# A change to a kernel

A Trainium2 kernel in raw Bass. Each change is traced through the code before it is run; then its result is given, and at the end why.

## The inputs

From the reference program:

~~~python
D_MODEL = 1024
BATCH = 1
SEQ = 256
DEPTH = 1
N_META = 16
BLOCK = 128
LEAD_PAD = BLOCK - N_META
SB_HEAD_DIM = 64
SB_WIDTH = D_MODEL // 2
SB_HEADS = SB_WIDTH // SB_HEAD_DIM
HG_HEAD_DIM = 128
HG_WIDTH = D_MODEL - SB_WIDTH
HG_HEADS = HG_WIDTH // HG_HEAD_DIM
MIX_WIDTH = SB_WIDTH + HG_WIDTH
IN_SPLITS = [SB_WIDTH, SB_WIDTH, SB_WIDTH, HG_WIDTH, HG_WIDTH, HG_WIDTH, HG_WIDTH]
IN_PROJ_WIDTH = sum(IN_SPLITS)
N_GROUPS = 4
EXPERTS_PER_GROUP = 8
N_EXPERTS = N_GROUPS * EXPERTS_PER_GROUP
TOP_K_IN_GROUP = 2
EXPERT_FF = D_MODEL // 2
MOE_BLOCK = 128
EPS = 1e-6
DEPTH_2 = 2
N_MEM = 256
HEAD_DIM = 64
MAIN_W = 3 * D_MODEL // 4
N_HEADS = MAIN_W // HEAD_DIM
MEM_HEADS = 4
MEM_W = D_MODEL - MAIN_W
MEM_HEAD_DIM = MEM_W // MEM_HEADS
MIX_W = MAIN_W + MEM_W
NSA_KV_HEADS = 1
NSA_KV_W = NSA_KV_HEADS * HEAD_DIM
CMP_LEN = 32
CMP_STRIDE = 16
CMP_HIDDEN = 4 * HEAD_DIM
SLC_BLOCK = 64
SLC_TOPK = 16
WINDOW = 512
NSA_Q_CHUNK = 64
FORCE_SCORE = 1.0e4
MOBA_BLOCK = 256
def setup_inputs(seed=0):
    out = dict(first_inputs(seed))
    for name, value in second_inputs(seed + 1).items():
        if name != "x":
            out[name + "_2"] = value
    return out
def setup_inputs(seed=0):
    import zlib
    import numpy as np
    out = dict(_drawn_inputs(seed))
    spreads = {}
    factors = {'hg_gain': 3.282,
     'g_ffn': 2.777,
     'b_router_group': 7.214,
     'b_router_expert': 6.059,
     'g_final': 2.701,
     'a_cmp_pe_k_2': 8.0,
     'a_cmp_w1_k_2': 3.085,
     'a_cmp_w2_k_2': 3.262,
     'a_cmp_pe_v_2': 6.098,
     'a_w_mem_kv_2': 2.828,
     'b_w_mem_kv_2': 2.88,
     'ffn_conv_b_2': 8.0}
    for name, (base, spread) in spreads.items():
        noise = np.random.default_rng([zlib.crc32(name.encode()), seed]).standard_normal(out[name].shape)
        drawn = base * np.exp(spread * noise) if base else spread * noise
        out[name] = jnp.asarray(drawn.astype(out[name].dtype))
    for name, factor in factors.items():
        out[name] = (out[name] * factor).astype(out[name].dtype)
    return out
~~~

## The kernel

This version passes the check below. Parts that the changes do not touch are left out, as marked.

~~~python
from contextlib import ExitStack
import concourse.bass as bass
import numpy as np
from concourse import mybir
F32 = mybir.dt.float32
BF16 = mybir.dt.bfloat16
U8 = mybir.dt.uint8
I32 = mybir.dt.int32
ALU = mybir.AluOpType
ACT = mybir.ActivationFunctionType
AX = mybir.AxisListType
P = 128
T = 256
TB = T // P
D = 1024
KT = D // P
META = 16
S1 = META + T
UNIT = 4096
RING = 6
HALF = 512
SB_HEADS, SB_D = 8, 64
HG_HEADS = 4
GROUPS, PER_GROUP = 4, 8
EXPERTS = GROUPS * PER_GROUP
# ... lines 26 to 28 left out
MEM = 256
# ... lines 30 to 32 left out
N_CMP = (T - CMP_LEN) // CMP_STRIDE + 1
CMP_PAD = 16
BUCKETS, MAX_DIST = 32, 128
D_FF = 2816
# ... lines 37 to 39 left out
DUO = 2 * SLOTS
DUOS = EXPERTS // 2
DUO_UNITS = ("gate", "up", "gate", "up", "down", "down")
# ... lines 43 to 48 left out
SCRATCH = 5
LOGITS = 4
# ... lines 51 to 60 left out
def bucket_table():
    def rows(dist):
# ... lines 63 to 68 left out
        out[bucket, np.arange(len(dist))] = dist >= 0
        out[BUCKETS] = dist < 0
# ... lines 71 to 82 stand in the diff
            order.extend([(f"ffn_in{layer}", j), (f"ffn_in{layer}", j + 1), (f"ffn_out{layer}", j // 2)])
        order.extend([(f"ffn_in{layer}", STEPS_F - 1), (f"ffn_out{layer}", STEPS_F // 2)])
# ... lines 85 to 88 left out
class Jobs:
    def __init__(self, banks):
        self.jobs, self.at, self.banks = [], {}, banks
    def add(self, name, engine, n):
        self.at[name] = len(self.jobs)
        self.jobs += [engine] * n
    def add_part(self, name, i, engine):
        self.at[name, i] = len(self.jobs)
        self.jobs.append(engine)
    def number(self, name, i=0):
        return self.at[name, i] if (name, i) in self.at else self.at[name] + i
    def bank(self, name, i=0):
# ... lines 101 to 104 left out
def first_block_order():
    return [("pack1", 0), ("dist", 0), ("dist", 1), ("hgq", 0), ("hgq", 1), ("kmT", 0), ("k1T", 0),
            ("sbq", 0), ("level", 0), ("sbq", 1), ("level", 1), ("sbk", 0), ("level", 2), ("sbk", 1), ("level", 3),
# ... lines 108 to 121 stand in the diff
    j.add("aT", "V", KT)
    j.add("hgf", "A", 4)
    for what, i in first_block_order():
# ... lines 125 to 128 left out
    for i in range(16 + 2):
        if i < 16:
            j.add(f"z{i}", "V", 1)
        if i >= 2:
            j.add(f"wT{i - 2}", "A", 1)
        for what, part in beside(i):
# ... lines 135 to 165 stand in the diff
    for layer in range(2):
        for pair in range(PAIRS):
# ... lines 168 to 175 left out
def build(nc, x, meta_tokens, lb_logits, g_mix, w_in, sb_gain, hg_gain, w_out, g_ffn, w_router_group,
# ... lines 177 to 181 left out
    units, first_unit = ring_units()
    jobs = plan_jobs()
    att = attention_units()
    with ExitStack() as ctx:
        def sb(name, shape, dt=F32):
            return ctx.enter_context(nc.sbuf_tensor(name, shape, dt))
        def sem(name):
            return ctx.enter_context(nc.semaphore(name))
        bank = [ctx.enter_context(nc.psum_tensor(f"bank{i}", [P, HALF], F32)) for i in range(8)]
        ring = sb("ring", [P, RING, UNIT])
        X = sb("X", [P, TB, D])
        R = sb("R", [P, TB, D])
        XT = sb("XT", [P, KT, S1])
        rowvec = sb("rowvec", [P, 2, D])
        km = [sb(f"km{i}", [P, 2, MEM]) for i in range(2)]
        vm = [sb(f"vm{i}", [P, 2, MEM]) for i in range(2)]
# ... lines 198 to 207 left out
        bias36 = sb("bias36", [P, 36])
        gains = sb("gains", [P, KT])
        w_router = sb("w_router", [P, KT, 36])
# ... lines 211 to 235 left out
        hgi = take(3 * HALF, 3, HALF)
        hgg = take(2 * HALF, 2, HALF)
# ... lines 238 to 248 left out
        scratch = ring[:, SCRATCH, :]
# ... lines 250 to 256 left out
        memT = ring[:, mem_slot, TB * D:TB * D + KT * MEM].rearrange("p (k t) -> p k t", t=MEM)
# ... lines 258 to 279 left out
        gated = take(TB * 4 * DUO, TB, 4 * DUO)
# ... lines 281 to 304 left out
        landed = [sem(f"landed{i}") for i in range(RING)]
        in_x, in_mem, in_small, in_dist = sem("in_x"), sem("in_mem"), sem("in_small"), sem("in_dist")
# ... lines 307 to 314 left out
        job_done = sem("job_done")
        emptied_a, emptied_v = sem("emptied_a"), sem("emptied_v")
# ... lines 317 to 324 left out
        wT_used = sem("wT_used")
        router_arg, router_exp = sem("router_arg"), sem("router_exp")
        moe = {k: sem(f"moe_{k}") for k in ("picks", "gathered", "taken", "gate_up", "silu", "hidden", "turned",
# ... lines 328 to 334 stand in the diff
            phase_sems[ph] = {k: sem(f"{ph}_{k}") for k in ("tile", "act", "hidden", "used", "first")}
        act2 = {ph: sem(f"{ph}_gelu") for ph in ("ffn0", "ffn1")}
        mulp = {ph: sem(f"{ph}_mul") for ph in ("ffn0", "ffn1")}
        rowvec_in = sem("rowvec_in")
        ln_done, normed = sem("ln_done"), sem("normed")
        mask_ready = sem("mask_ready")
        conv1 = {ph: sem(f"{ph}_conv1") for ph in ("ffn0", "ffn1")}
# ... lines 342 to 358 left out
        def use_count(n):
            return sum(arrivals(m) for m in range(n % RING, n + 1, RING))
        emptied = {"A": emptied_a, "V": emptied_v}
        def to_fill(pe, name, i=0):
            n = jobs.number(name, i)
            if n >= jobs.banks:
                engine, count = jobs.emptied(n - jobs.banks)
                pe.wait_ge(emptied[engine], count)
            return bank[n % jobs.banks]
        def filled(engine, name, i=0):
            n = jobs.number(name, i)
            engine.wait_ge(job_done, n + 1)
            return bank[n % jobs.banks]
        def wait_emptied(engine, name, i=0):
            who, count = jobs.emptied(jobs.number(name, i))
            engine.wait_ge(emptied[who], count)
# ... lines 375 to 398 left out
        def sm(at, n):
            return small[:, at:at + n]
# ... lines 401 to 406 left out
        def _(sp):
# ... lines 408 to 419 left out
                "b_out": lambda c: kmaj(b_w_out_2[0, :, c * HALF:(c + 1) * HALF]),
# ... lines 421 to 427 stand in the diff
                last_job["w_in", c] = job
            for c, job in ((0, ("a_q", 1)), (1, ("a_kv", 1)), (2, ("a_qm", 0))):
# ... lines 430 to 434 left out
            for c in range(2):
                for w in ("a_out", "b_out"):
                    last_job[w, c] = (w, 2 + c)
# ... lines 438 to 445 stand in the diff
                    sp.wait_ge(job_done, jobs.number(*last_job[what, c]) + 1)
                elif what[:-1] in ("gate", "up"):
                    sp.wait_ge(moe["gate_up"], 2 * c + int(what[-1]) + 1)
                elif what[:-1] == "down":
                    sp.wait_ge(moe["down"], 2 * c + int(what[-1]) + 1)
# ... lines 451 to 454 left out
            def load(n):
# ... lines 456 to 480 left out
            def expert_half(what, half, n, pair):
                src = experts[what][0].rearrange("e (p k) n -> p e (k n)", p=P)[:, pair, half * (UNIT // 2):(half + 1) * (UNIT // 2)]
                return ring[:, n % RING, :].rearrange("p (r m) -> p r m", r=2), src
# ... lines 484 to 497 left out
            sp.dma_start(w_router[:, :, GROUPS:36], by_lane(w_router_expert[0])).then_inc(in_small, 16)
            sp.dma_start(gains[:, :], g_ffn[0].rearrange("(p k) -> p k", p=P)).then_inc(in_small, 16)
            for v, at, n in ((b_router_group, 0, GROUPS), (b_router_expert, GROUPS, EXPERTS)):
                sp.dma_start(bias36[:, at:at + n], bass.AP(tensor=v.tensor, offset=v.offset, ap=[[0, P], [1, n]])).then_inc(in_small, 16)
            for kv, v in enumerate((a_cmp_w2_k_2, a_cmp_w2_v_2)):
                sp.dma_start(w2[:, kv, :, :], kmaj(v[0])).then_inc(in_small, 16)
# ... lines 504 to 511 stand in the diff
                    sp.wait_ge(moe["down" if what == "down" else "gate_up"], i * 2 + (half - 1))
                    dst, src = expert_half(what, half, base + u, bass.ds(i * 2, 2))
                    sp.dma_start(dst, src).then_inc(landed[(base + u) % RING], 16)
# ... lines 515 to 530 stand in the diff
                sp.dma_start(out[0, tb * P:(tb + 1) * P, :], X[:, tb, :]).then_inc(stored, 16)
            sp.wait_ge(stored, 16 * TB)
        @block.tensor
        def _(pe):
            def transposes(name, i, pairs):
# ... lines 536 to 538 left out
                last.then_inc(job_done, 1)
            def product(dst, pairs):
                for k, (lhsT, rhs) in enumerate(pairs):
                    last = pe.matmul(dst, lhsT, rhs, start=k == 0, stop=k == len(pairs) - 1)
                return last
            def to_cols(name, rows, tiles=KT):
# ... lines 545 to 555 stand in the diff
            pe.wait_ge(pool_const, 3)
# ... lines 557 to 573 left out
            def mem_columns(j):
                if j == 0:
                    pe.wait_ge(landed[mem_slot], use_count(w_at["mem", 0]))
                transposes("memT", j, [((P, r * T + tb * P, P), mem_rows[:, tb, (2 * j + r) * P:(2 * j + r + 1) * P])
                                       for r in range(2) for tb in range(TB)])
            def mem_product(name, part):
                if (name, part) == ("mem_a", 0):
# ... lines 581 to 593 stand in the diff
                w = w_in_unit(c)
                b = to_fill(pe, name, i)
                for r in range(1 if wide else 2):
                    m, n, src = (i, S1, slice(0, S1)) if wide else (2 * i + r, T, slice(META, S1))
                    last = product(b[:, r * T:r * T + n], [(w[:, k, m * P:(m + 1) * P], XT[:, k, src]) for k in range(KT)])
                last.then_inc(job_done, 1)
# ... lines 600 to 718 left out
            def block_bias():
                pe.wait_ge(tables_in, 16 * 3)
                b = to_fill(pe, "cbT")
                for tb in range(TB):
                    at = tb * HEADS * CMP_PAD
# ... lines 724 to 729 stand in the diff
                elif what == "s0":
                    meta_state()
                elif what == "s1":
# ... lines 733 to 742 stand in the diff
                    mixed_out(int(what[-1]), i)
                elif what[:-1] == "x2T":
# ... lines 745 to 750 stand in the diff
                if 2 <= i < 18:
# ... lines 752 to 754 left out
                for what, part in beside(i):
# ... lines 756 to 774 stand in the diff
            everyone = ones[:, 0:P]
# ... lines 776 to 783 stand in the diff
            def down(hidden, w, first_block=None):
# ... lines 785 to 797 left out
            base = first_unit["moe"]
            def gather(i):
                for k in range(KT):
                    dst = bank[2 + k // 4][:, (k % 4) * P:(k % 4 + 1) * P]
                    last = product(dst, [(R[:, tb, k * P:(k + 1) * P], quad_pick(tb, i)) for tb in range(TB)])
                return last
# ... lines 804 to 844 left out
            def moe_gate_up(e, half, i, first=False):
                gate_w, up_w = arrived(e, 2 * half, i), arrived(e, 2 * half + 1, i)
                if half == 0:
                    pe.wait_ge(moe["taken"], i * 2 + 2 * (e // 2) + 2)
                    if not first:
                        pe.wait_ge(moe["row"], i * 2 + (e - 1))
                gate_up(e, half, gate_w, up_w).then_inc(moe["gate_up"], 1)
            def moe_turn(e, i):
                pe.wait_ge(moe["gated"], i + (e // 2 + 1))
                pe.wait_ge(moe["hidden"], i * 2 + (e + 1))
                turn(e).then_inc(moe["turned"], 1)
            def moe_down(e, i):
                for half in range(2):
                    w = arrived(e, 4 + half, i)
                    if half == 0:
                        pe.wait_ge(moe["turned_copied"], i * 2 + (e + 1))
                    outputs(e, half, w).then_inc(moe["down"], 1)
            def moe_combine(e, i, start=False):
                pe.wait_ge(moe["row"], i * 2 + (e + 1))
                combine(e, start).then_inc(moe["combined"], 1)
# ... lines 865 to 882 left out
            pe.wait_ge(moe["picks"], 2)
            moe_quad(0, first=True)
# ... lines 885 to 897 stand in the diff
                with pe.Fori(0, more) as p:
                    with pe.Fori(0, DUOS // 2) as i:
                        pe.wait_ge(ov["picks"], p + 1)
                        pe.wait_ge(ov["done"], p * DUOS + i * 2 + 1)
                        gather(i).then_inc(ov["gathered"], 1)
                        pe.wait_ge(ov["taken"], p * (DUOS // 2) + i + 1)
                        for r in range(2):
# ... lines 905 to 907 left out
                            pe.wait_ge(ov["gated"], p * (DUOS // 2) + i + 1)
                            pe.wait_ge(ov["hidden"], p * DUOS + i * 2 + (r + 1))
                            turn(r).then_inc(ov["turned"], 1)
                            pe.wait_ge(ov["turned_copied"], p * DUOS + i * 2 + (r + 1))
                            outputs(r, 0, weights_of(0, 4))
# ... lines 913 to 921 stand in the diff
                def scores(u):
                    _, kind, pair, tb, h = att[u]
                    before = u - 4 if kind == "nsa" else u - 1 if kind == "mem" and att[u - 2][1] == "nsa" else u - 2
                    if before >= mine[0]:
                        pe.wait_ge(at_m, halves_by(before))
                    for seg in range(2):
# ... lines 928 to 933 left out
                        dst = bank[u % 4][:, seg * w:(seg + 1) * w] if kind == "nsa" else bank[2 * (u % 2) + seg][:, 0:w]
# ... lines 935 to 1004 left out
            twice(b, T, a_cols(832, 64)).then_inc(job_done, 1)
            b = to_fill(pe, "a_kv", 1)
            twice(b, 0, a_cols(896, 64))
            twice(b, T, a_cols(1024, 64)).then_inc(job_done, 1)
            b = to_fill(pe, "a_v")
# ... lines 1010 to 1015 stand in the diff
            for j in range(16):
                for kv in range(2):
# ... lines 1018 to 1023 stand in the diff
                rows = slice(32 * kv, 32 * kv + N_CMP)
# ... lines 1025 to 1030 stand in the diff
            for r in range(2):
                product(b[64 * r:64 * r + 64, 0:CMP_PAD], [(w2[:, 0, m, :], hidT[:, m, 0:CMP_PAD]) for m in range(2)])
            for r in range(4):
                last = product(b[32 * r:32 * r + 32, 64:128], [(hidT[:, 2 + m, :], w2[:, 1, m, :]) for m in range(2)])
            last.then_inc(job_done, 1)
            wait_emptied(pe, "cmp_kv")
            for tb in range(TB):
                b = to_fill(pe, "cmp_l", tb)
                for pair in range(PAIRS):
                    last = pe.matmul(b[:, pair * 32:pair * 32 + 32], qT[:, pair, tb * P:(tb + 1) * P],
# ... lines 1041 to 1046 stand in the diff
                for i in range(n):
                    for tb in range(TB):
# ... lines 1049 to 1055 stand in the diff
            rows_from("a_out", [("a_out", 0), ("a_out", 1)], mixT)
            def ffn(layer):
                ph = phase_sems[f"ffn{layer}"]
                base = first_unit[f"ffn{layer}"]
# ... lines 1060 to 1082 left out
                    ffn_up(j + 1, 0)
                    ffn_down(j, 0)
# ... lines 1085 to 1090 stand in the diff
            def kv_cols(at, n):
                return lambda k: wk[at // HALF][:, k, at % HALF:at % HALF + n]
# ... lines 1093 to 1112 left out
        def _(act):
            step = chained(act, act_step)
            def empty(name, i, *moves):
                b = filled(act, name, i)
                for dst, src, func in moves:
                    last = act.activation(dst, src(b), func)
                last.then_inc(emptied_a, 1)
# ... lines 1120 to 1202 left out
            def other(what, i):
                if what == "hgi":
# ... lines 1205 to 1207 left out
                    empty("hgi", i, (hgi[0:n, i, :], lambda b: b[0:n, :], ACT.Copy))
                elif what == "hgg":
# ... lines 1210 to 1220 stand in the diff
                    if (what, i) == ("x2T0", 0):
                        act.wait_ge(in_small, 16 * 7)
# ... lines 1223 to 1237 left out
            for what, part in last_rows():
                if emptier(what, part) == "A":
# ... lines 1240 to 1245 stand in the diff
                        b = filled(act, name, 2 * tb + j)
                        for r in range(4):
                            k = 4 * j + r
                            dst, src = XT[:, k, tb * P:(tb + 1) * P], b[:, r * P:(r + 1) * P]
                            if bias is None:
                                last = act.activation(dst, src, ACT.Copy, scale=gain[:, k:k + 1])
                            else:
# ... lines 1253 to 1258 stand in the diff
            act.activation(sm(240, 2), sm(240, 2), ACT.Exp).then_inc(router_exp, 1)
            def silu(e):
# ... lines 1261 to 1263 left out
            def moe_silu(e, i, first=False):
                act.wait_ge(moe["gate_up"], i * 4 + (2 * e + 2))
                if not first:
                    act.wait_ge(moe["hidden"], i * 2 + (e - 1))
                silu(e).then_inc(moe["silu"], 1)
            def moe_turned(e, i, first=False):
                act.wait_ge(moe["turned"], i * 2 + (e + 1))
                if not first:
                    act.wait_ge(moe["combined"], i * 2 + (e - 1))
                turned(e).then_inc(moe["turned_copied"], 1)
# ... lines 1274 to 1278 left out
            moe_silu(0, 0, first=True)
            moe_turned(0, 0, first=True)
# ... lines 1281 to 1289 stand in the diff
                with act.Fori(0, more) as p:
                    with act.Fori(0, DUOS // 2) as i:
                        for r in range(2):
                            count = p * DUOS + i * 2 + (r + 1)
                            act.wait_ge(ov["up"], count)
# ... lines 1295 to 1306 stand in the diff
            empty_normed("xTa", cols[:, PACK["g_final"][0]:PACK["g_final"][0] + KT], None)
            for j in range(3):
# ... lines 1309 to 1314 left out
            empty("a_kv", 1, (kT[:, 0:2, :], pair, ACT.Copy))
            empty("a_v", 0, (vrow0[:, :, :].rearrange("p b (c n) -> p b c n", c=2),
# ... lines 1317 to 1328 stand in the diff
            for r in range(4):
                last = act.activation(vz[32 * r:32 * r + 32, r, :], b[32 * r:32 * r + 32, 64:128], ACT.Copy)
            last.then_inc(emptied_a, 1)
            act.wait_ge(cmp_e, 1)
            act.activation(sm(340, 12 * 16 + 0), sm(340, 192), ACT.Exp).then_inc(cmp_e, 1)
# ... lines 1334 to 1339 stand in the diff
                mine = [u for u, key in enumerate(att) if key[0] == layer]
# ... lines 1341 to 1403 left out
        def _(dve):
            step = chained(dve, dve_step)
            tt, ts, stt = dve.tensor_tensor, dve.tensor_scalar, dve.scalar_tensor_tensor
            def emptied_self():
                dve.wait_ge(emptied_v, emptied_self.count)
            emptied_self.count = 0
            def count_emptied(instruction):
                emptied_self.count += 1
                instruction.then_inc(emptied_v, 1)
# ... lines 1413 to 1567 left out
            def other(what, i):
                if what == "s1":
                    next_state()
                elif what == "ohg":
# ... lines 1572 to 1577 stand in the diff
            dve.wait_ge(sb_mask, 2)
# ... lines 1579 to 1593 left out
            def columns_last(name, i, columns):
                b = filled(dve, name, i)
                gain, bias = columns
                for r in range(4):
                    k = 4 + r
                    dst, src = XT[:, k, P:2 * P], b[:, r * P:(r + 1) * P]
# ... lines 1600 to 1604 left out
            for what, part in last_rows():
                if emptier(what, part) == "V":
# ... lines 1607 to 1619 stand in the diff
                step(tt(per_tb(scratch), src, wide(best, n), ALU.is_lt))
# ... lines 1621 to 1656 left out
            def picks(experts):
                at = slice(experts.start * SLOTS, experts.stop * SLOTS)
                n = experts.stop - experts.start
                for tb in range(TB):
                    last = tt(pick[:, tb, at].rearrange("p (e s) -> p e s", s=SLOTS),
                              sm(900, SLOTS).unsqueeze(1).broadcast_to([P, n, SLOTS]),
                              pos[:, tb * EXPERTS + experts.start:tb * EXPERTS + experts.stop].unsqueeze(2).broadcast_to([P, n, SLOTS]),
                              ALU.is_equal)
                return last
# ... lines 1666 to 1679 left out
            dve.tensor_copy(extra[:, :], sm(841, 1)).then_inc(moe["extra_known"], 1)
            def take_gathered(j):
                dst = xg[:, :, :].rearrange("p r (k s) -> p k r s", s=DUO)
                for r in range(2):
                    last = tt(dst[:, 4 * j:4 * j + 4, r, :],
                              bank[2 + j][:, :].rearrange("p (k r s) -> p k r s", r=2, s=DUO)[:, :, r, :],
                              gains[:, 4 * j:4 * j + 4].unsqueeze(2).broadcast_to([P, 4, DUO]), ALU.mult)
                return last
# ... lines 1688 to 1691 left out
            def gates_of(i):
                for tb in range(TB):
                    for c in range(2):
                        last = tt(gated[:, tb, :].rearrange("p (r c x s) -> p c r x s", r=2, c=2, x=2)[:, c],
                                  quad_pick(tb, i).rearrange("p (r x s) -> p r x s", r=2, x=2),
                                  weight[:, bass.ds(i * 4 + tb * EXPERTS, 4)].rearrange("p (r x) -> p r x", r=2).unsqueeze(3).broadcast_to([P, 2, 2, SLOTS]),
                                  ALU.mult)
                return last
# ... lines 1700 to 1706 left out
            def moe_hidden(e, i, first=False):
                dve.wait_ge(moe["silu"], i * 2 + (e + 1))
                if not first:
                    dve.wait_ge(moe["turned"], i * 2 + (e - 1))
                hidden(e).then_inc(moe["hidden"], 1)
            def moe_row(e, i, first=False):
                dve.wait_ge(moe["down"], i * 4 + (2 * e + 2))
                if not first:
                    dve.wait_ge(moe["combined"], i * 2 + (e - 1))
                row(e).then_inc(moe["row"], 1)
# ... lines 1717 to 1724 left out
            gates_of(0).then_inc(moe["gated"], 1)
            moe_hidden(0, 0, first=True)
            moe_quad(0, first=True)
            with dve.Fori(1, DUOS // 2 - 1) as i:
# ... lines 1729 to 1739 stand in the diff
                    ts(pos, pos, -float(SLOTS), None, ALU.add).then_inc(ov_places, 1)
                    dve.wait_ge(ov_places, p + 1)
                    picks(slice(0, EXPERTS)).then_inc(ov["picks"], 1)
                    with dve.Fori(0, DUOS // 2) as i:
                        dve.wait_ge(ov["gathered"], p * (DUOS // 2) + i + 1)
# ... lines 1745 to 1748 left out
                        gates_of(i).then_inc(ov["gated"], 1)
                        for r in range(2):
                            count = p * DUOS + i * 2 + (r + 1)
                            dve.wait_ge(ov["silu"], count)
                            hidden(r).then_inc(ov["hidden"], 1)
# ... lines 1754 to 1760 stand in the diff
                    v = X[:, tb, n * HALF:(n + 1) * HALF]
# ... lines 1762 to 1882 left out
                def add(tb, n):
                    b = filled(dve, name, 2 * tb + n)
                    v = X[:, tb, n * HALF:(n + 1) * HALF]
                    count_emptied(stt(v, v, ALPHA, b[:, :], ALU.mult, ALU.add))
                    emptied_self()
                return add
            def add_y(name):
                def add(tb, n):
                    if tb == 0:
                        dve.wait_ge(phase_sems[name]["first"], 1)
                    else:
                        dve.wait_ge(phase_sems[name]["used"], STEPS_F)
                    v = X[:, tb, n * HALF:(n + 1) * HALF]
                    step(stt(v, v, ALPHA, bank[4 + 2 * tb + n][:, :], ALU.mult, ALU.add))
# ... lines 1897 to 2024 left out
~~~

## The check

Each version is built for the chip and then run in the instruction-level simulator with its race detector on. The run must end, and the outputs must be finite and agree with the reference within bounds. A version can fail by a data race, a semaphore race, a deadlock, NaN or inf, wrong values, a read of memory that it has not written, or a refusal by the build. The simulator fills memory that was never written with NaN and refuses most reads of bytes that still belong to an earlier tile.

## Change 1, to the kernel above

~~~diff
--- before.py
+++ after.py
@@ -71,12 +71,12 @@
         return out
     return np.concatenate([rows(T - 1 - np.arange(DIST_REV)), rows(np.arange(DIST_FWD) - FWD_ZERO)], 1)
 def ring_units():
-    order = [("w_in", c) for c in (4, 3, 0, 1, 2)] + [("scratch", 0), ("w_in", 5), ("mem", 0), ("w_in", 6)]
-    order += [("mem_kv_a", 0), ("mem_kv_b", 0), ("scratch", 1), ("w_out", 0), ("mem", 1), ("w_out", 1)]
+    order = [("w_in", c) for c in (4, 3, 0, 1, 2)] + [("scratch", 0), ("w_in", 5), ("w_in", 6), ("w_out", 0), ("w_out", 1)]
     first = {"moe": len(order)}
     order += [(f"{w}{u // 2 % 2 if u < 4 else u % 2}", e) for e in range(DUOS) for u, w in enumerate(DUO_UNITS)]
-    order += [("a_in", c) for c in range(3)] + [("cmp_k", 0), ("cmp_v", 0)]
-    order += [("a_out", c) for c in range(2)]
+    first["second"] = len(order)
+    order += [("mem", 0), ("mem_kv_a", 0), ("a_in", 0), ("a_in", 1), ("a_in", 2), ("cmp_k", 0)]
+    order += [("mem", 1), ("a_out", 0), ("cmp_v", 0), ("mem_kv_b", 0), ("a_out", 1)]
     def ffn(layer):
         first[f"ffn{layer}"] = len(order)
         for j in range(0, STEPS_F - 1, 2):
@@ -108,14 +108,15 @@
             ("sbk", 2), ("level", 4), ("sbk", 3), ("level", 5), ("sbv", 0), ("level", 6), ("sbv", 1), ("level", 7),
             ("sbv", 2)]
 def beside(i):
-    return {0: [("hgi", 0)], 1: [("hgi", 1)], 2: [("hgi", 2)], 3: [("s0", 0), ("s1", 0), ("hgg", 0), ("hgg", 1)],
-            5: [("ohg", 0)], 6: [("memT", j) for j in range(4)], 7: [("ohg", 1)], 8: [("mem_a", 0)], 9: [("mem_a", 1)],
-            13: [("mT0", 0), ("mT0", 1)], 14: [("w_out0", 0)], 15: [("w_out0", 1)]}.get(i, [])
+    return {0: [("hgi", 0)], 2: [("hgi", 1)], 4: [("hgi", 2)], 5: [("s0", 0), ("s1", 0)], 6: [("hgg", 0)], 7: [("ohg", 0)],
+            9: [("hgg", 1)], 10: [("ohg", 1)], 13: [("mT0", 0), ("mT0", 1)], 14: [("w_out0", 0)], 15: [("w_out0", 1)]}.get(i, [])
 def last_rows():
-    return [("x2T0", 0), ("x2T0", 1), ("mem_b", 0), ("mT1", 0), ("mT1", 1), ("w_out1", 0), ("w_out1", 1), ("cbT", 0), ("mem_b", 1),
-            ("x2T1", 0), ("x2T1", 1)]
+    return [("x2T0", 0), ("x2T0", 1), ("mT1", 0), ("mT1", 1), ("router", 0), ("w_out1", 0), ("w_out1", 1), ("cbT", 0),
+            ("x2T1", 0), ("x2T1", 1), ("router", 1)]
+def between(name, tb):
+    return {("xTa", 1): [("mem_a", 1)], ("xTf0", 0): [("mem_b", 2)], ("xTf0", 1): [("mem_b", 3)]}.get((name, tb), [])
 def emptier(what, i):
-    return "V" if what in ("s1", "ohg", "w_out0", "w_out1") or (what, i) == ("x2T1", 1) else "A"
+    return "V" if what in ("s1", "ohg", "w_out0", "w_out1", "router") or (what, i) == ("x2T1", 1) else "A"
 def plan_jobs():
     j = Jobs(4)
     j.add("pack", "A", 1)
@@ -135,31 +136,41 @@
             j.add_part(what, part, emptier(what, part))
     for what, part in last_rows():
         j.add_part(what, part, emptier(what, part))
-    j.add("router", "V", 1)
+    def add_normed(name):
+        for tb in range(TB):
+            j.add_part(name, 2 * tb, "A")
+            if tb == 0:
+                j.add_part(name, 1, "A")
+            else:
+                j.add(name + "_last", "V", 1)
+            for what, part in between(name, tb):
+                j.add_part(what, part, "A")
     j.add("pos", "V", 1)
-    j.add("xTa", "A", 3)
-    j.add("xTa_last", "V", 1)
+    j.add("memT", "A", 4)
+    j.add_part("mem_a", 0, "A")
+    add_normed("xTa")
     j.add("a_q", "A", 3)
     j.add("a_kv", "A", 2)
     j.add("a_v", "A", 1)
+    j.add_part("mem_a", 2, "A")
     j.add("cmp_h", "A", 1)
+    j.add_part("mem_a", 3, "A")
     j.add("cmp_hT", "A", 2)
+    j.add_part("mem_b", 0, "A")
     j.add("cmp_kv", "A", 1)
     j.add("cmp_l", "V", 2)
     j.add("a_qm", "A", 1)
+    j.add_part("mem_b", 1, "A")
     j.add("cmp_pT", "A", 2)
     j.add("a_out", "V", 4)
-    j.add("xTf0", "A", 3)
-    j.add("xTf0_last", "V", 1)
-    j.add("xTb", "A", 3)
-    j.add("xTb_last", "V", 1)
+    add_normed("xTf0")
+    add_normed("xTb")
     j.add("b_k", "A", 3)
     j.add("b_v", "A", 4)
     j.add("b_q", "A", 3)
     j.add("b_qm", "A", 1)
     j.add("b_out", "V", 4)
-    j.add("xTf1", "A", 3)
-    j.add("xTf1_last", "V", 1)
+    add_normed("xTf1")
     return j
 def attention_units():
     units = []
@@ -328,7 +339,7 @@
                                             "turned_copied", "down", "row", "extra_known", "gated", "combined")}
         ov = {k: sem(f"over_{k}") for k in ("picks", "loaded", "gathered", "taken", "up", "silu", "hidden", "turned",
                                             "turned_copied", "down", "row", "gated", "done")}
-        ov_places, ov_through = sem("over_places"), sem("over_through")
+        ov_places, ov_saved, ov_back = sem("over_places"), sem("over_saved"), sem("over_back")
         sums_ready = sem("sums_ready")
         phase_sems = {}
         for ph in ("ffn0", "ffn1"):
@@ -421,7 +432,7 @@
             }
             def slot(n, a, b):
                 return ring[:, n % RING, 0:a * b].rearrange("p (a b) -> p a b", b=b)
-            last_job = {("mem_kv_a", 0): ("mem_a", 1), ("mem_kv_b", 0): ("mem_b", 1), ("mem", 1): ("mem_b", 1),
+            last_job = {("mem_kv_a", 0): ("mem_a", 3), ("mem_kv_b", 0): ("mem_b", 3), ("mem", 1): ("mem_b", 3),
                         ("w_out", 0): ("w_out1", 0), ("w_out", 1): ("w_out1", 1), ("cmp_k", 0): ("cmp_h", 0), ("cmp_v", 0): ("cmp_h", 0)}
             for c, job in ((4, ("hgf", 3)), (3, ("hgq", 1)), (5, ("hgi", 2)), (6, ("hgg", 1)), (0, ("sbq", 1)),
                            (1, ("sbk", 3)), (2, ("sbv", 2))):
@@ -438,8 +449,7 @@
             def wait_read(n):
                 what, c = units[n]
                 if what == "scratch":
-                    if c == 1:
-                        sp.wait_ge(wT_used, 2 * SB_HEADS)
+                    sp.wait_ge(wT_used, 2 * SB_HEADS)
                 elif (what, c) == ("mem", 0):
                     return
                 elif (what, c) in last_job:
@@ -504,8 +514,8 @@
             for n in range(SCRATCH, first_unit["moe"]):
                 load(n)
             base = first_unit["moe"]
-            for n in range(base, base + 6):
-                load(n)
+            for u in (0, 2, 3, 1, 4, 5):
+                load(base + u)
             with sp.Fori(1, DUOS) as i:
                 for u, what in enumerate(DUO_UNITS):
                     half = u // 2 if u < 4 else u - 4
@@ -515,16 +525,23 @@
             sp.wait_ge(moe["extra_known"], 1)
             more = sp.value_load(extra[0:1, 0:1], min_val=0, max_val=PASSES - 1)
             with sp.If(more > 0):
-                for k in ("gate_up", "down"):
-                    sp.wait_ge(moe[k], EXPERTS)
+                last_pair = [base + 6 * (DUOS - 1) + u for u in range(6)]
+                for n in last_pair:
+                    sp.wait_ge(landed[n % RING], use_count(n))
                 with sp.Fori(0, more) as p:
                     with sp.Fori(0, DUOS) as i:
                         sp.wait_ge(ov["done"], p * DUOS + i + 1)
                         for u, what in enumerate(DUO_UNITS):
                             dst, src = expert_half(what, u // 2 if u < 4 else u - 4, base + u, bass.ds(i * 2, 2))
                             sp.dma_start(dst, src).then_inc(ov["loaded"], 16)
-                sp.wait_ge(ov_through, 1)
-            for n in range(base + 3 * EXPERTS, len(units)):
+                sp.wait_ge(ov["done"], more * DUOS + 1)
+                for u, what in enumerate(DUO_UNITS):
+                    dst, src = expert_half(what, u // 2 if u < 4 else u - 4, base + u, slice(2 * (DUOS - 1), 2 * DUOS))
+                    sp.dma_start(dst, src).then_inc(ov_back, 16)
+            second = first_unit["second"]
+            for u in (0, 1, 2, 3, 4, 5, 8, 9, 7, 10):
+                load(second + u)
+            for n in range(first_unit["ffn0"], len(units)):
                 load(n)
             for tb in range(TB):
                 sp.wait_ge(ln_done, 8 + tb)
@@ -545,11 +562,13 @@
                 for j in range(tiles // 2):
                     transposes(name, j, [((P, r * T + tb * P, P), rows[:, tb, (2 * j + r) * P:(2 * j + r + 1) * P])
                                          for r in range(2) for tb in range(TB)])
-            def normed_to_cols(name, before, rows=X, ready=normed):
+            def normed_to_cols(name, ahead, rows=X, ready=normed):
                 for tb in range(TB):
-                    pe.wait_ge(ready, before + tb + 1)
+                    pe.wait_ge(ready, ahead + tb + 1)
                     for j in range(2):
                         transposes(*((name + "_last", 0) if (tb, j) == (1, 1) else (name, 2 * tb + j)), [((P, r * P, P), rows[:, tb, (4 * j + r) * P:(4 * j + r + 1) * P]) for r in range(4)])
+                    for what, part in between(name, tb):
+                        mem_product(what, part)
                 for j in range(3):
                     wait_emptied(pe, name, j)
                 wait_emptied(pe, name + "_last")
@@ -581,13 +600,12 @@
                     wait_emptied(pe, "memT", 3)
                 w = wait_weights(pe, ("mem_kv" + name[-2:], 0)).rearrange("p (k n) -> p k n", n=HALF)
                 b = to_fill(pe, name, part)
-                for m in range(2):
-                    if part == 0:
-                        pairs = [(w[:, k, m * P:(m + 1) * P], memT[:, k, :]) for k in range(KT)]
-                    else:
-                        pairs = [(memT[:, k, m * P:(m + 1) * P], w[:, k, MEM:2 * MEM]) for k in range(KT)]
-                    last = product(b[:, m * MEM:(m + 1) * MEM], pairs)
-                last.then_inc(job_done, 1)
+                m = part % 2
+                if part < 2:
+                    pairs = [(w[:, k, m * P:(m + 1) * P], memT[:, k, :]) for k in range(KT)]
+                else:
+                    pairs = [(memT[:, k, m * P:(m + 1) * P], w[:, k, MEM:2 * MEM]) for k in range(KT)]
+                product(b[:, 0:MEM], pairs).then_inc(job_done, 1)
             def w_in_unit(c):
                 return wait_weights(pe, ("w_in", c)).rearrange("p (k n) -> p k n", n=HALF)
             def cols_job(name, i, c, wide):
@@ -724,6 +742,15 @@
                     pe.transpose(b[:, at:at + P], ctmp[:, 0, tb * P:(tb + 1) * P], ident[:, :])
                     last = pe.transpose(b[:, at + P:at + P + 64], ctmp[0:64, 1, tb * P:(tb + 1) * P], ident[0:64, 0:64])
                 last.then_inc(job_done, 1)
+            def route(tb):
+                if tb == 0:
+                    pe.wait_ge(in_small, 16 * 7)
+                    wait_emptied(pe, "x2T0", 1)
+                else:
+                    wait_emptied(pe, "x2T1", 0)
+                    wait_emptied(pe, "x2T1", 1)
+                b = to_fill(pe, "router", tb)
+                product(b[:, 0:36], [(XT[:, k, tb * P:(tb + 1) * P], w_router[:, k, :]) for k in range(KT)]).then_inc(job_done, 1)
             def other(what, i):
                 if what in ("hgi", "hgg"):
                     rows_job(what, i, 5 if what == "hgi" else 6)
@@ -733,10 +760,6 @@
                     block_state()
                 elif what == "ohg":
                     hg_outputs(i)
-                elif what == "memT":
-                    mem_columns(i)
-                elif what in ("mem_a", "mem_b"):
-                    mem_product(what, i)
                 elif what[:-1] == "mT":
                     mixed_columns(int(what[-1]), i)
                 elif what[:-1] == "w_out":
@@ -745,6 +768,8 @@
                     ffn_columns(int(what[-1]), i)
                 elif what == "cbT":
                     block_bias()
+                elif what == "router":
+                    route(i)
             for i in range(16 + 3):
                 if i < 16:
                     sb_scores(i)
@@ -756,19 +781,12 @@
                     other(what, part)
             for what, part in last_rows():
                 other(what, part)
-            for what, part in (("x2T0", 1), ("x2T1", 0), ("x2T1", 1)):
-                wait_emptied(pe, what, part)
             def rows_from(name, keys, lhs):
                 for tb in range(TB):
                     for n, key in enumerate(keys):
                         w = wait_weights(pe, key).rearrange("p (k n) -> p k n", n=HALF)
                         b = to_fill(pe, name, 2 * tb + n)
                         product(b[:, :], [(lhs[:, k, tb * P:(tb + 1) * P], w[:, k, :]) for k in range(KT)]).then_inc(job_done, 1)
-            pe.wait_ge(in_small, 16 * 7)
-            b = to_fill(pe, "router")
-            for tb in range(TB):
-                last = product(b[:, tb * 64:tb * 64 + 36], [(XT[:, k, tb * P:(tb + 1) * P], w_router[:, k, :]) for k in range(KT)])
-            last.then_inc(job_done, 1)
             pe.wait_ge(gate_ready, 1)
             b = to_fill(pe, "pos")
             sel = [sm(650 + EXPERTS * tb, EXPERTS) for tb in range(TB)]
@@ -776,8 +794,8 @@
             product(b[:, 0:EXPERTS], [(tri[:, :], sel[0])])
             product(b[:, EXPERTS:2 * EXPERTS], [(everyone, sel[0]), (tri[:, :], sel[1])])
             product(b[:, 2 * EXPERTS:3 * EXPERTS], [(everyone, sel[0]), (everyone, sel[1])]).then_inc(job_done, 1)
-            for name in ("router", "pos"):
-                wait_emptied(pe, name)
+            wait_emptied(pe, "router", 1)
+            wait_emptied(pe, "pos")
             def clear_y():
                 for y in range(4):
                     pe.matmul(bank[4 + y][:, :], zeros[:, 0:P], zeros[:, :], start=True, stop=False)
@@ -885,13 +903,7 @@
             with pe.Fori(1, DUOS // 2 - 1) as i:
                 moe_quad(i)
             e = DUOS - 1
-            moe_gate_up(e, 0, 0)
             moe_combine(e - 1, 0)
-            moe_gate_up(e, 1, 0)
-            moe_turn(e, 0)
-            moe_down(e, 0)
-            moe_combine(e, 0)
-            pe.wait_ge(moe["combined"], DUOS)
             pe.wait_ge(moe["extra_known"], 1)
             more = pe.value_load(extra[0:1, 0:1], min_val=0, max_val=PASSES - 1)
             with pe.If(more > 0):
@@ -913,9 +925,22 @@
                             outputs(r, 1, weights_of(0, 5)).then_inc(ov["down"], 1)
                             pe.wait_ge(ov["row"], p * DUOS + i * 2 + (r + 1))
                             combine(r).then_inc(ov["done"], 1)
+                pe.wait_ge(ov["picks"], more + 1)
+                gather(DUOS // 2 - 1).then_inc(ov["gathered"], 1)
+                pe.wait_ge(ov["taken"], more * (DUOS // 2) + 1)
+                pe.wait_ge(ov["gated"], more * (DUOS // 2) + 1)
+                pe.wait_ge(ov_back, 16 * 6)
+            moe_gate_up(e, 0, 0)
+            moe_gate_up(e, 1, 0)
+            moe_turn(e, 0)
+            moe_down(e, 0)
+            moe_combine(e, 0)
             for y in range(4):
                 last = pe.matmul(bank[4 + y][:, :], zeros[:, 0:P], zeros[:, :], start=False, stop=True)
             last.then_inc(sums_ready, 1)
+            for j in range(4):
+                mem_columns(j)
+            mem_product("mem_a", 0)
             attention = [0]
             def attend(layer):
                 mine = [u for u, key in enumerate(att) if key[0] == layer]
@@ -1010,6 +1035,7 @@
             for tb in range(TB):
                 last = product(b[:, tb * T:tb * T + 228], [(XT[:, k, tb * P:(tb + 1) * P], a_cols(960, 228)(k)) for k in range(KT)])
             last.then_inc(job_done, 1)
+            mem_product("mem_a", 2)
             pe.wait_ge(cmp_in, 1)
             wc = [wait_weights(pe, (key, 0)).rearrange("p (j n) -> p j n", n=CMP_HID) for key in ("cmp_k", "cmp_v")]
             b = to_fill(pe, "cmp_h")
@@ -1018,6 +1044,7 @@
                     last = pe.matmul(b[32 * kv:32 * kv + N_CMP, 0:CMP_HID], logit[2][:, kv, j * N_CMP:(j + 1) * N_CMP], wc[kv][:, j, :],
                                      start=j == 0, stop=j == 15)
             last.then_inc(job_done, 1)
+            mem_product("mem_a", 3)
             wait_emptied(pe, "cmp_h")
             for kv in range(2):
                 b = to_fill(pe, "cmp_hT", kv)
@@ -1025,6 +1052,7 @@
                 for m in range(2):
                     last = pe.transpose(b[:, m * CMP_PAD:m * CMP_PAD + N_CMP], hrow[rows, m * P:(m + 1) * P], ident[rows, rows])
                 last.then_inc(job_done, 1)
+            mem_product("mem_b", 0)
             wait_emptied(pe, "cmp_hT", 1)
             pe.wait_ge(in_small, 16 * 7)
             b = to_fill(pe, "cmp_kv")
@@ -1041,6 +1069,7 @@
                                      kz[:, :, :].rearrange("p a b -> p (a b)"), start=True, stop=True)
                 last.then_inc(job_done, 1)
             tiles("a_qm", 0, [a_cols(1188 + r * P, P) for r in range(2)])
+            mem_product("mem_b", 1)
             pe.wait_ge(cmp_x, 2)
             for j, n in enumerate((2, 1)):
                 b = to_fill(pe, "cmp_pT", j)
@@ -1049,7 +1078,7 @@
                         last = pe.transpose(b[:, i * T + tb * P:i * T + (tb + 1) * P],
                                             pc[:, tb, (2 * j + i) * P:(2 * j + i + 1) * P], ident[:, :])
                 last.then_inc(job_done, 1)
-            for name, i in (("cmp_l", 0), ("cmp_l", 1), ("a_qm", 0), ("cmp_pT", 0), ("cmp_pT", 1)):
+            for name, i in (("cmp_l", 0), ("cmp_l", 1), ("a_qm", 0), ("mem_b", 1), ("cmp_pT", 0), ("cmp_pT", 1)):
                 wait_emptied(pe, name, i)
             attend(0)
             pe.wait_ge(at_oc, 8)
@@ -1085,6 +1114,7 @@
                 ffn_down(10, 0, final=True)
             pe.wait_ge(zero_ready, 1)
             normed_to_cols("xTf0", 2)
+            wait_emptied(pe, "mem_b", 3)
             ffn(0)
             normed_to_cols("xTb", 4)
             wk = [wait_weights(pe, ("kv", c)).rearrange("p (k n) -> p k n", n=HALF) for c in range(3)]
@@ -1210,11 +1240,6 @@
                     empty("hgg", i, (hgg[:, i, :], lambda b: b[:, :], ACT.Silu))
                 elif what == "s0":
                     empty("s0", 0, (S0, lambda b: b[:, :], ACT.Copy))
-                elif what == "memT":
-                    empty("memT", i, (memT[:, 2 * i:2 * i + 2, :], lambda b: b[:, :].rearrange("p (a t) -> p a t", t=T), ACT.Copy))
-                elif what in ("mem_a", "mem_b"):
-                    dst = (km, vm)[i][0 if what == "mem_a" else 1]
-                    empty(what, i, (dst[:, :, :].rearrange("p a b -> p (a b)"), lambda b: b[:, :], ACT.Copy))
                 elif what[:-1] == "mT":
                     columns(what, int(what[-1]), i, lambda k: cols[:, PACK["sb_gain"][0] + k:PACK["sb_gain"][0] + k + 1])
                 elif what[:-1] == "x2T":
@@ -1240,6 +1265,9 @@
                     if (what, part) == ("x2T1", 0):
                         mixed_root(1)
                     other(what, part)
+            def mem_kept(what, part):
+                dst = (km, vm)[part // 2][0 if what == "mem_a" else 1]
+                empty(what, part, (dst[:, part % 2, :], lambda b: b[:, 0:MEM], ACT.Copy))
             def empty_normed(name, gain, bias):
                 for tb in range(TB):
                     for j in range(2 - tb):
@@ -1253,6 +1281,8 @@
                                 last = act.activation(dst, src, ACT.Identity, scale=cols[:, gain + k:gain + k + 1],
                                                       bias=cols[:, bias + k:bias + k + 1])
                         last.then_inc(emptied_a, 1)
+                    for what, part in between(name, tb):
+                        mem_kept(what, part)
             act.wait_ge(router_arg, 1)
             act.activation(sm(200, 8), sm(200, 8), ACT.Exp).then_inc(router_exp, 1)
             act.wait_ge(router_arg, 2)
@@ -1281,9 +1311,6 @@
             moe_quad(0, first=True)
             with act.Fori(1, DUOS // 2 - 1) as i:
                 moe_quad(i)
-            e = DUOS - 1
-            moe_silu(e, 0)
-            moe_turned(e, 0)
             act.wait_ge(moe["extra_known"], 1)
             more = act.value_load(extra[0:1, 0:1], min_val=0, max_val=PASSES - 1)
             with act.If(more > 0):
@@ -1295,12 +1322,21 @@
                             silu(r).then_inc(ov["silu"], 1)
                             act.wait_ge(ov["turned"], count)
                             turned(r).then_inc(ov["turned_copied"], 1)
+            e = DUOS - 1
+            moe_silu(e, 0)
+            moe_turned(e, 0)
+            def mem_turned(j):
+                empty("memT", j, (memT[:, 2 * j:2 * j + 2, :], lambda b: b[:, :].rearrange("p (a t) -> p a t", t=T), ACT.Copy))
             for tb in range(TB):
                 act.wait_ge(y_used, tb + 1)
                 act.activation(R[:, tb, :], X[:, tb, :], ACT.Square, accum_out=sm(10 + tb, 1)).then_inc(sq_ready, 1)
+                mem_turned(tb)
             for tb in range(TB):
                 act.wait_ge(stat_ready, 2 + tb)
                 act.activation(sm(12 + tb, 1), sm(12 + tb, 1), ACT.Sqrt).then_inc(sq_ready, 1)
+            for j in range(2, 4):
+                mem_turned(j)
+            mem_kept("mem_a", 0)
             def empty_ln(name, layer, which):
                 at = PACK_ROWS + layer * LAYER_ROWS
                 empty_normed(name, at + LAYER_PACK[f"ln{which}_g"][0], at + LAYER_PACK[f"ln{which}_b"][0])
@@ -1317,12 +1353,15 @@
                              lambda b: b[:, :].rearrange("p (b c n) -> p b c n", b=2, n=64)[:, :, 0:3:2, :], ACT.Copy),
                   (sm(260, 72).rearrange("p (b g) -> p b g", b=2),
                    lambda b: b[:, :].rearrange("p (b n) -> p b n", b=2)[:, :, 192:228], ACT.Sigmoid))
+            mem_kept("mem_a", 2)
             act.wait_ge(pool_step, 1)
             empty("cmp_h", 0, *[(hrow[32 * kv:32 * kv + N_CMP, :], lambda b, kv=kv: b[32 * kv:32 * kv + N_CMP, 0:CMP_HID],
                                  ACT.Gelu_apprx_tanh) for kv in range(2)])
+            mem_kept("mem_a", 3)
             for kv in range(2):
                 empty("cmp_hT", kv, (hidT[:, 2 * kv:2 * kv + 2, 0:N_CMP],
                                      lambda b: b[:, 0:2 * CMP_PAD].rearrange("p (m n) -> p m n", n=CMP_PAD)[:, :, 0:N_CMP], ACT.Copy))
+            mem_kept("mem_b", 0)
             b = filled(act, "cmp_kv")
             for r in range(2):
                 act.activation(kz[64 * r:64 * r + 64, r, :], b[64 * r:64 * r + 64, 0:CMP_PAD], ACT.Copy)
@@ -1334,6 +1373,7 @@
             act.wait_ge(cmp_e, 3)
             act.activation(sm(340, 192), sm(340, 192), ACT.Exp).then_inc(cmp_e, 1)
             empty("a_qm", 0, (qmT[:, :, :], pair, ACT.Copy))
+            mem_kept("mem_b", 1)
             for j, n in enumerate((2, 1)):
                 empty("cmp_pT", j, (pcT[:, 2 * j:2 * j + n, :], lambda b, n=n: b[:, 0:n * T].rearrange("p (a t) -> p a t", t=T), ACT.Copy))
             def attend(layer):
@@ -1572,6 +1612,10 @@
                     step(heads_arrived(1, i))
                 elif what[:-1] == "w_out":
                     mixed_added(int(what[-1]), i)
+                elif what == "router":
+                    dve.wait_ge(in_small, 16 * 7)
+                    b = filled(dve, "router", i)
+                    count_emptied(tt(sm(650 + 36 * i, 36), b[:, 0:36], bias36[:, :], ALU.add))
                 elif what == "x2T1":
                     dve.wait_ge(in_small, 16 * 7)
                     columns_last(what, 1, (gains, None))
@@ -1607,13 +1651,11 @@
                     if what == "x2T1":
                         mixed_scaled(1)
                     other(what, part)
+            emptied_self()
             def empty_last(name, columns):
                 columns_last(name + "_last", 0, columns)
             per_tb = lambda v: v.rearrange("p (b n) -> p b n", b=TB)
-            b = filled(dve, "router")
             rl = per_tb(sm(650, 72))
-            count_emptied(tt(rl, per_tb(b[:, 0:128])[:, :, 0:36], bias36[:, :].unsqueeze(1).broadcast_to([P, TB, 36]), ALU.add))
-            emptied_self()
             wide = lambda v, n: v.unsqueeze(2).broadcast_to([P, TB, n])
             iota = lambda n: sm(900, n).unsqueeze(1).broadcast_to([P, TB, n])
             def first_best(dst, src, best, n, scratch, index):
@@ -1729,11 +1771,12 @@
                 moe_quad(i)
             e = DUOS - 1
             moe_row(e - 1, 0)
-            moe_hidden(e, 0)
-            moe_row(e, 0)
-            dve.wait_ge(moe["combined"], DUOS)
+            dve.wait_ge(moe["extra_known"], 1)
             more = dve.value_load(extra[0:1, 0:1], min_val=0, max_val=PASSES - 1)
             with dve.If(more > 0):
+                dve.wait_ge(moe["combined"], DUOS - 1)
+                dve.tensor_copy(sm(64, 64), pos).then_inc(ov_saved, 1)
+                dve.wait_ge(ov_saved, 1)
                 dve.memset(sm(860, 1), 0.0).then_inc(ov["done"], 1)
                 with dve.Fori(0, more) as p:
                     dve.wait_ge(ov["done"], p * DUOS + 1)
@@ -1754,7 +1797,16 @@
                             dve.wait_ge(ov["down"], count)
                             row(r).then_inc(ov["row"], 1)
                 dve.wait_ge(ov["done"], more * DUOS + 1)
-                dve.memset(sm(861, 1), 0.0).then_inc(ov_through, 1)
+                dve.tensor_copy(pos, sm(64, 64)).then_inc(ov_saved, 1)
+                dve.wait_ge(ov_saved, 2)
+                picks(slice(0, EXPERTS)).then_inc(ov["picks"], 1)
+                dve.wait_ge(ov["picks"], more + 1)
+                gates_of(DUOS // 2 - 1).then_inc(ov["gated"], 1)
+                dve.wait_ge(ov["gathered"], more * (DUOS // 2) + 1)
+                take_gathered(0)
+                take_gathered(1).then_inc(ov["taken"], 1)
+            moe_hidden(e, 0)
+            moe_row(e, 0)
             dve.wait_ge(sums_ready, 1)
             for tb in range(TB):
                 for n in range(2):
~~~

### Trace

1. Hunks in order.
- Ring order: mem units move to the second half; `first["second"]` is new.
- Job order: `beside`, `last_rows`, `between`, `emptier` and `plan_jobs`. Router becomes two jobs, mem products become eight, and memT and mem jobs follow `pos`.
- Semaphores: `ov_through` goes; `ov_saved` and `ov_back` come.
- SP: `last_job`, scratch wait, load orders, overflow entry and exit.
- PE: `normed_to_cols`, one-tile `mem_product`, `route`, last pair moved behind the If, mem jobs spread out.
- ACT: `mem_kept`, `mem_turned`, last pair moved.
- DVE: router part in `other`, pos saved in `sm(64, 64)`, last quad rebuilt after overflow.

2. Ring numbers. w_in 4,3,0,1,2 are n=0..4, scratch 5, w_in 5 and 6 are 6 and 7, w_out 8 and 9, so moe is 10. 16 pairs of six units make 96, so `second` is 106. Then mem 0 is 106 (slot 4), mem_kv_a 107 (5), a_in 108..110 (0,1,2), cmp_k 111 (3), mem 1 112 (4), a_out 0 113 (5), cmp_v 114 (0), mem_kv_b 115 (1), a_out 1 116 (2), ffn0 117 (3). Scratch falls in slot 5, matching `SCRATCH = 5`.

3. First loads. SP loads 5..9, then 10, 12, 13, 11, 14, 15. Predecessors in the slots are w_in 2, w_in 5, w_in 6, scratch, w_out 0 and w_out 1. Unit 11 now needs `sp.wait_ge(wT_used, 2 * SB_HEADS)`, that is 16, without the old `c == 1` test. The only scratch unit is c=0, so the removed condition would have skipped this wait; dropping it closes the slot. w_out is issued before any of these waits, so `w_out1` can run.

4. Second loads: `(0, 1, 2, 3, 4, 5, 8, 9, 7, 10)`. Index 6 is mem 1, a reservation without a transfer. Could SP block on a job that needs a later load? 114 waits for a_q 1, 115 for a_kv 1, 113 for mem_a 3, 116 for a_qm 0. cmp_h needs 111 and 114; mem_a 3 needs 107; mem_b 0 needs 115, issued before the mem_a 3 wait. No cycle. Unit 118 reuses slot 4 and waits for mem 1, listed as mem_b 3, so memT survives until its last reader. 121 reuses mem_kv_b's slot and waits for mem_b 3 too. The bodies of `load` and `arrivals` are left out.

5. Does any PE order differ from job order? After `pos`: memT 0..3, mem_a 0, xTa 0,1,2, xTa_last, mem_a 1, a_q, a_kv, a_v, mem_a 2, cmp_h, mem_a 3, cmp_hT, mem_b 0, cmp_kv, cmp_l, a_qm, mem_b 1, cmp_pT. PE emits exactly that. ACT empties memT 0,1 after the squares, 2,3 after the roots, mem_a 0, then `empty_normed` with mem_a 1 after xTa 2; the later `mem_kept` calls fall at matching places. For xTf0 both sides give 0, 1, mem_b 2, 2, mem_b 3, with the last on V. The counts on `emptied_a` agree.

6. ACT waits for `y_used` before emptying memT 0, while PE fills four banks. `y_used` comes from DVE after `sums_ready`, which PE posts before `mem_columns`. mem_a 0 waits for memT 3, emptied after `stat_ready`, which depends on DVE and the squares. This chain ends.

7. Banks 0..3 are shared by MoE and jobs. Before memT, PE has passed `moe_combine(e, 0)`, which waits `row` 16; `moe_turn` waited for hidden 16 and `moe_down` for turned_copied 16. Every MoE evacuation is therefore finished. y banks 4..7, still read by DVE, are not touched by memT. PSUM conflicts raise an error per the Trainium skill's PSUM page, and here the banks are disjoint.

8. mem shapes: `b[:, 0:MEM]` to `dst[:, part % 2, :]`, 256 columns each. Parts 0,1 fill the two rows of km, 2,3 those of vm, the same operand pairs as before. vm for mem_a is covered before `attend(0)` by the added wait on mem_b 1, whose ACT count includes mem_a 3. For layer two, `wait_emptied(pe, "mem_b", 3)` stands before `ffn(0)`.

9. Router. `route(0)` waits for x2T0 part 1 (ACT's count covers part 0); `route(1)` waits for x2T1 0 on A and x2T1 1 on V. DVE handles V parts in the order router 0, w_out1 0, w_out1 1, x2T1 1, router 1, equal to the job list. Output columns 650..685 and 686..721 agree with `rl`. The new `emptied_self()` after the loop orders these with the later reads. The removed x2T waits are replaced inside `route(1)`. Whether columns 650..685 carry something else earlier lies in lines left out.

10. hgg 1 now follows ohg 0. hgg's rows are per token block, and ohg writes all heads of one block (4×128 columns fill a bank), so ohg 0 should need only hgg 0; hgg 1 at i=9 precedes ohg 1 at i=10. The body is left out.

11. Last MoE pair without overflow. Quads cover hidden through 14 and rows through 13; then DVE does row 14, and PE `moe_combine(14)` gives combined 15. gate_up(15,0) waits taken 16 and row 14; silu waits gate_up 32 and hidden 14; row(15) waits down 32 and combined 14. All reachable.

12. Overflow with more=1. DVE waits combined 15, saves pos, waits `ov_saved` 1, raises done to 1. Every earlier PE reader of `pick`, `xg` and the weight slots precedes combine 14 on PE's in-order queue. SP first waits `landed` for units 100..105, so no load is still writing when overflow loads begin. done runs 1 to 17. SP then reloads six parts with `ov_back`, reaching 96, which PE awaits.

13. Rebuild: DVE at done 17 copies pos back, waits `ov_saved` 2, raises picks to 2, which it awaits itself before `gates_of(7)`. PE waits picks 2, gathers, gathered 9; DVE waits 9, takes, taken 9, gated 9; PE waits both. The loop gives eight of each per pass, so 9 fits. `landed` counts are untouched by overflow, so `arrived` still reads true.

14. Could the later loads overwrite the restored pair? 106 waits gate_up 31 and 110 waits down 31, posted only by the real last pair. That closes it. `sm(64, 64)` must be free during MoE; its other users do not appear in the printed lines. 64 columns match pos, and DVE may copy SBUF to SBUF.

15. Every followed chain closes. The riskiest new access is the overflow overwriting of the last pair's slots and gathered rows; `pe.wait_ge(ov_back, 16 * 6)` with the `ov["taken"]` and `ov["gated"]` waits closes it. Residual doubt is an alias of `sm(64, 64)`, the early router columns, or an unseen ring alias. The forecast is a pass.

Verdict before the run: it passes the check (chance of passing: 80 in 100).

### Result

The version passed the check. It also gave the right result on a Trainium2 chip.

## Why change 1 passed

A near version failed with a data race:

~~~text
PsumBankConflict: PSUM bank conflict (core 0): Activation READ(bank0) and the earlier PE WRITE(bank0) both use PSUM bank 0, partitions 0-31, and nothing orders them: the earlier instruction is PE instruction #2184 and engine Activation is only synchronized with PE instructions through #2172.
Prior Instruction I-2607 :  PE Matmult out=[dt.float32@bank0_set:[[512, 128], [1, 256]]] in=[dt.float32@XT_set+1904:[[2176, 128], [1, 256]], dt.float32@ring_set+15872:[[24576, 128], [1, 128]]] start_tensor_calc=False stop_tensor_calc=True tile_size=(128, 128) tile_position=(0, 0) 
[cut]
~~~

From that version to this one:

~~~diff
--- before.py
+++ after.py
@@ -1115,4 +1115,5 @@
             pe.wait_ge(zero_ready, 1)
             normed_to_cols("xTf0", 2)
+            wait_emptied(pe, "mem_b", 3)
             ffn(0)
             normed_to_cols("xTb", 4)
~~~

The weak place is the end of `normed_to_cols("xTf0", 2)`. Jobs go round four banks, and `to_fill` makes PE wait until a bank is emptied. Inside that call the order is `xTf0` 0, 1, `mem_b` 2, `xTf0` 2, `xTf0_last`, `mem_b` 3. Its closing waits cover `xTf0` 0 to 2 and `xTf0_last`. ACT empties in that same order, so the wait on `xTf0` 2 also covers `mem_b` 2, but nothing covers `mem_b` 3.

In the near version `ffn(0)` followed at once. The message's PE write takes `ring_set+15872`, which is 3*4096 + 3584, slot 3, where unit 117 (`ffn0`) lies, and `XT_set+1904`, which is 7*272, k = 7. It is therefore the last step of an early `ffn(0)` product into bank 0. The Activation read is likely the `mem_kept` copy of `mem_b` 3, ordered only through PE #2172, twelve before #2184. The message names bank 0 but not that job.

`wait_emptied(pe, "mem_b", 3)` holds PE until that copy is done. `mem_a` 1 ends `xTa` in the same way, but the jobs after it go through `to_fill`. The rule that two engines on one bank and quadrant must be ordered comes from the message and from the Trainium skill's PSUM page.

The trace in hindsight. The forecast was right. Not one step is false. Step 8 quoted the deciding line, `wait_emptied(pe, "mem_b", 3)`, but credited it only with having vm ready for layer two. Step 7 compared banks for MoE against jobs, and no step asked what `ffn(0)` writes into bank 0 after the last job, so the real risk was closed without being seen. Steps 4, 10 and 11 lean on left-out bodies (`load`, `hg_outputs`, `moe_quad`). The pass clears the early router columns on the path that was run. Whether the `more > 0` branch ran is not printed, so the alias of `sm(64, 64)` and steps 12 to 14 remain argued from code only, not shown by a run.

To carry over. When a job is appended after the last one that a helper waits for, check that the next phase either takes its banks through the same wait or waits for that job by name. A wait placed for an operand can also be the only guard of a PSUM bank.
